# A change to a kernel

A Trainium2 kernel in Tile. Each change is traced through the code before it is run; then its result is given, and at the end why.

## The inputs

From the reference program:

~~~python
D_MODEL = 1024
BATCH = 1
SEQ = 2048
DEPTH = 1
DEC_BATCH = 8
DEC_SEQ = 8
PAST_LEN = 4096
PAGE_SIZE = 128
ATT_HEADS = 8
ATT_KV_HEADS = 2
ATT_GROUP = ATT_HEADS // ATT_KV_HEADS
ATT_HEAD_DIM = 64
ATT_WIDTH = ATT_HEADS * ATT_HEAD_DIM
KV_WIDTH = ATT_KV_HEADS * ATT_HEAD_DIM
WINDOW = 128
ATT_BLOCK = 128
ROPE_THETA = 10000.0
GLA_HEADS = 4
GLA_WIDTH = D_MODEL // 2
GLA_DV = GLA_WIDTH // GLA_HEADS
GLA_KEY_WIDTH = GLA_WIDTH // 2
GLA_DK = GLA_KEY_WIDTH // GLA_HEADS
GLA_GATE_RANK = 16
GLA_GATE_TAU = 16.0
GLA_CHUNK = 16
EPS = 1e-6
NEG = -1e30
IN_COLS = 2 * ATT_WIDTH + 2 * KV_WIDTH + 2 * GLA_KEY_WIDTH + 2 * GLA_WIDTH + GLA_GATE_RANK + 2 * D_MODEL
kernel_name = "hybrid_swa_sink_gla_parallel_adaln_step"
_drawn_inputs = setup_inputs
def setup_inputs(seed: int = 0) -> dict:
    key = jax.random.key(seed)
    ks = jax.random.split(key, 24)
    f32 = jnp.float32
    win = min(WINDOW, PAST_LEN)
    def nrm(k, shape, s=1.0):
        return jax.random.normal(k, shape, f32) * s
    return {
        'x_prompt': nrm(ks[0], (BATCH, SEQ, D_MODEL)),
        'x_sample': nrm(ks[1], (DEC_BATCH, DEC_SEQ, D_MODEL)),
        'cache_win_k': nrm(ks[2], (DEPTH, DEC_BATCH, win, ATT_KV_HEADS, ATT_HEAD_DIM)),
        'cache_win_v': nrm(ks[3], (DEPTH, DEC_BATCH, win, ATT_KV_HEADS, ATT_HEAD_DIM)),
        'state_gla': nrm(ks[4], (DEPTH, DEC_BATCH, GLA_HEADS, GLA_DK, GLA_DV)),
        'c_prompt': nrm(ks[5], (BATCH, D_MODEL)),
        'c_sample': nrm(ks[6], (DEC_BATCH, D_MODEL)),
        'norm_g': 1.0 + nrm(ks[7], (DEPTH, D_MODEL), 0.02),
        'w_ada': nrm(ks[8], (DEPTH, D_MODEL, 3 * D_MODEL), D_MODEL ** -0.5),
        'b_ada': nrm(ks[9], (DEPTH, 3 * D_MODEL), 0.02),
        'w_in': nrm(ks[10], (DEPTH, D_MODEL, IN_COLS), D_MODEL ** -0.5),
        'q_norm_g': 1.0 + nrm(ks[11], (DEPTH, ATT_HEAD_DIM), 0.02),
        'k_norm_g': 1.0 + nrm(ks[12], (DEPTH, ATT_HEAD_DIM), 0.02),
        'attn_sinks': nrm(ks[13], (DEPTH, ATT_HEADS), 0.5),
        'w_gla_gate': nrm(ks[14], (DEPTH, GLA_GATE_RANK, GLA_KEY_WIDTH), GLA_GATE_RANK ** -0.5),
        'b_gla_gate': nrm(ks[15], (DEPTH, GLA_KEY_WIDTH), 0.02),
        'gla_norm_g': 1.0 + nrm(ks[16], (DEPTH, GLA_DV), 0.02),
        'w_branch_att': nrm(ks[17], (DEPTH, ATT_WIDTH, D_MODEL), ATT_WIDTH ** -0.5),
        'w_branch_gla': nrm(ks[18], (DEPTH, GLA_WIDTH, D_MODEL), GLA_WIDTH ** -0.5),
        'w_out': nrm(ks[19], (DEPTH, D_MODEL, D_MODEL), D_MODEL ** -0.5),
    }
def setup_inputs(seed=0):
    import zlib
    import numpy as np
    out = dict(_drawn_inputs(seed))
    spreads = {}
    factors = {'q_norm_g': 200.0,
     'k_norm_g': 26.575,
     'attn_sinks': 200.0,
     'b_gla_gate': 4.985,
     'gla_norm_g': 61.586}
    for name, (base, spread) in spreads.items():
        noise = np.random.default_rng([zlib.crc32(name.encode()), seed]).standard_normal(out[name].shape)
        drawn = base * np.exp(spread * noise) if base else spread * noise
        out[name] = __import__('jax').numpy.asarray(drawn.astype(out[name].dtype))
    for name, factor in factors.items():
        out[name] = (out[name] * factor).astype(out[name].dtype)
    return out
~~~

## The kernel

This version passes the check below. Parts that the changes do not touch are left out, as marked.

~~~python
from contextlib import ExitStack, nullcontext
import numpy as np
import concourse.bass as bass
import concourse.tile as tile
from concourse import mybir
F32 = mybir.dt.float32
F32R = mybir.dt.float32r
I32 = mybir.dt.int32
AF = mybir.ActivationFunctionType
ALU = mybir.AluOpType
AX = mybir.AxisListType
PSUM = bass.MemoryType.PSUM
DRAM = bass.MemoryType.DRAM
P = 128
D = 1024
NC = 8
NPT = 16
ST = 64
EPS = 1e-6
NEG = -1e30
NB = 576
NQK = 640
NA1 = 784
SEG = {m: n for n, m in enumerate((2, 4, 8, 16, 32, 64, 128))}
def f(ap):
    return ap.bitcast(F32)
# ... lines 27 to 32 left out
def sample_view(t):
    return t.rearrange("p a d t -> p (a d t)")[:, :2 * NC * ST].rearrange("p (d a t) -> p d (a t)", d=NC, a=2)
def sample_product(nc, out, x, w, rows, cs):
    for r in rows:
        for b in range(2):
            nc.tensor.matmul(out, x[:, r], w[b][:, r, cs], start=(r == rows[0] and b == 0),
                             stop=(r == rows[-1] and b == 1))
def sample_sum(nc, dst, ps):
    nc.scalar.copy(dst, ps[ST:2 * ST])
    nc.vector.tensor_tensor(dst, ps[:ST], dst, op=ALU.add)
# ... lines 43 to 54 left out
    nc.scalar.activation(e, c, AF.Exp, scale=-1.0)
# ... lines 56 to 66 left out
    ps = pp.tile([P, 512], F32, tag="pt", name=name)
# ... lines 68 to 92 left out
            ps = pp.tile([P, 2, 9], F32, tag="pt", name=f"modT{d}")
# ... lines 94 to 99 left out
def rstd_small(k, pool, ssq, T, n, name, tag, bufs=4):
# ... lines 101 to 106 left out
def phase_a1(k, cp, dp):
    tc, nc, I, O = k.tc, k.nc, k.i, k.o
    k.h_dram = {}
    k.oa_dram = {}
    with ExitStack() as es:
        wp = es.enter_context(tc.tile_pool(name="a1w", bufs=1))
        hp = es.enter_context(tc.tile_pool(name="a1h", bufs=2))
        xp = es.enter_context(tc.tile_pool(name="a1x", bufs=2))
        rp = es.enter_context(tc.tile_pool(name="a1r", bufs=2))
        ps_d = es.enter_context(tc.tile_pool(name="a1pd", bufs=2, space=PSUM))
        ps_s = es.enter_context(tc.tile_pool(name="a1ps", bufs=3, space=PSUM))
        ps_o = es.enter_context(tc.tile_pool(name="a1po", bufs=1, space=PSUM))
        ps_t = es.enter_context(tc.tile_pool(name="a1pt", bufs=2, space=PSUM))
        whi = wp.tile([P, NC, NA1], F32R, tag="whi", name="whi")
        wlo = wp.tile([P, NC, NA1], F32R, tag="wlo", name="wlo")
        cw = es.enter_context(tc.tile_pool(name="a1c", bufs=1))
        ctx = {}
        def load(i):
            T = P if i < NPT else ST
            c = ctx[i] = {"T": T}
            c["x"] = xp.tile([P, D], F32, tag="x", name=f"x{i}", bufs=2)
            c["h"] = xp.tile([P, NC, P], F32, tag="h", name=f"h{i}", bufs=4)
            nc.sync.dma_start(c["x"][:T], I["x_prompt"][i * P:(i + 1) * P, :] if i < NPT else I["x_sample"])
            if i not in early:
                nc.sync.dma_start(c["h"][:, :, :T], I["xT_prompt"][i] if i < NPT else I["xT_sample"])
            c["trig"] = rp.tile([P, 2, 64], F32, tag="trig", name=f"trig{i}", bufs=4)
            nc.sync.dma_start(c["trig"], I["trig"][:, i])
        early = k.order1[:3]
        with tc.tile_pool(name="a1m", bufs=1) as mp:
# ... lines 136 to 138 left out
        sp = es.enter_context(tc.tile_pool(name="a1s", bufs=2, reuse_waits="tile"))
# ... lines 140 to 161 left out
                    pt = ps_o.tile([P, 4, P], F32, tag="po", name=f"pt{i}_{g}")
# ... lines 163 to 171 left out
                pt = ps_t.tile([P, 1, 512], F32, tag="pt", name=f"pt{i}")
# ... lines 173 to 182 left out
            hs = hp.tile([P, 2, NC, P], F32R, tag="hs", name=f"hs{i}")
# ... lines 184 to 205 left out
            raw = rp.tile([P, NA1], F32, tag="raw", name=f"raw{i}")
# ... lines 207 to 222 left out
            raw = rp.tile([P, NA1], F32, tag="raw", name=f"raw{i}")
            for lo, hi in ((0, 512), (512, NA1)):
                pd = ps_d.tile([P, 512], F32, tag="pd", name=f"pd{i}_{lo}")[:, :hi - lo]
# ... lines 226 to 231 left out
            sq = rp.tile([P, NQK], F32, tag="sq", name=f"sq{i}", bufs=1)
            nc.scalar.activation(sq[:T], raw[:T, 0:NQK], AF.Square)
            ss = sp.tile([P, 10], F32, tag="ss", name=f"ss{i}")
# ... lines 235 to 269 left out
            nm = sp.tile([P, n], F32, tag="nm", name=f"nm{i}")
            es_ = sp.tile([P, n], F32, tag="es", name=f"es{i}")
# ... lines 272 to 330 left out
            po = ps_o.tile([P, 4, P], F32, tag="po", name=f"po{i}")
# ... lines 332 to 334 left out
                    pt = ps_t.tile([P, 4, P], F32, tag="pt", name=f"pp{i}_{n}_{g}")
# ... lines 336 to 343 left out
            oT = sp.tile([P, 4, P], F32, tag="oT", name=f"oT{i}")
# ... lines 345 to 348 left out
        def attn_sample():
            c = ctx[NPT]
            q, kk, v, T = c["q"], c["k"], c["v"], ST
# ... lines 352 to 356 left out
            pq = ps_t.tile([P, 4, P], F32, tag="pt", name="spq")
# ... lines 358 to 373 left out
            for g in range(2):
                pt = ps_t.tile([P, 4, P], F32, tag="pt", name=f"spk{g}")
# ... lines 376 to 378 left out
            pt = ps_t.tile([P, 4, P], F32, tag="pt", name="spkn")
# ... lines 380 to 399 left out
            pt = ps_t.tile([P, 4, P], F32, tag="pt", name="spp0")
# ... lines 401 to 403 left out
            pt = ps_t.tile([P, 4, P], F32, tag="pt", name="spp1")
# ... lines 405 to 407 left out
            po = ps_o.tile([P, 4, P], F32, tag="po", name="spo")
            for kv in range(2):
                rows = slice(kv * 64, kv * 64 + 64)
# ... lines 411 to 417 left out
            oT = sp.tile([P, 4, ST], F32, tag="oT", name="soT")
            nc.scalar.copy(oT, po[:, :, :ST])
            od = dp.tile([P, 4, ST], F32, tag="od_s", name="od_s")
# ... lines 421 to 433 left out
        for fn in (front, dense):
            for i in early:
                fn(i)
        pipeline(tc, k.order1, ((front, 1, 40), (gate, 5, 0), (load, 0, 0), (a, 5, 0), (dense, 2, 120), (b, 6, 0), (rope, 3, 0)), skip=(load, front, dense))
def pipeline(tc, items, stages, skip=()):
    for n in range(len(items) + max(lag for _, lag, _ in stages)):
        for fn, lag, later in stages:
            if (3 if fn in skip else 0) <= n - lag < len(items):
                with tc.high_priority(offset=-later) if later else nullcontext():
                    fn(items[n - lag])
class G:
    def __init__(self, key, T, m0, C):
# ... lines 446 to 519 stand in the diff
            nc.vector.scalar_tensor_tensor(la, pz, 0.0, az, op0=ALU.min, op1=ALU.subtract)
            c["la"] = la
        def sums(i):
            c = ctx[i]
            T, g, la = c["T"], c["g"], c["la"]
            R = sp.tile([P, g.L + 1, 2, T], F32, tag="R", name=f"R{i}")
            K = sp.tile([P, g.L, 2, T], F32, tag="X", name=f"X{i}")
            flat = lambda ap: ap.rearrange("p j t -> p (j t)")
            nc.gpsimd.memset(K[:, :, 1, T - 1:], 0.0)
            for l, m in enumerate(g.ms[:-1] + [g.C]):
                z = seg[:, SEG[m], :2 * T]
                nc.vector.tensor_tensor_scan(flat(R[:, l]), z, flat(la), 0.0, ALU.mult, ALU.add)
                nc.vector.tensor_tensor_scan(flat(K[:, l])[:, 0:2 * T - 1][:, ::-1], flat(la)[:, 1:][:, ::-1],
                                             z[:, 1:][:, ::-1], 0.0, ALU.add, ALU.mult)
            nc.scalar.activation(R[:, :g.L], R[:, :g.L], AF.Exp, scale=1 / 16)
# ... lines 535 to 609 stand in the diff
        def levels(i):
# ... lines 611 to 617 stand in the diff
                    for j in range(2):
                        nc.tensor.matmul(pl[:T, l - l0, 2 * j:2 * j + 2, :H],
                                         Kl[:, l, j, :] if l < L - 1 else c["kT"][:, j, :T], Q[:, j, l],
                                         start=True, stop=True)
                for l in range(l0, min(L, l0 + 2)):
                    m = g.ms[l]
                    n = H // m
                    nc.vector.copy_predicated(
                        AT[:T].rearrange("p h (n s m) -> p h n s m", s=2, m=m)[:, :, :, 1, :],
                        g.mask[:T, l, :].rearrange("p (n m) -> p n m", m=m).unsqueeze(1).to_broadcast((T, 4, n, m)),
# ... lines 628 to 648 stand in the diff
                    for j in range(2):
                        nc.vector.scalar_tensor_tensor(S[:, j], st["S"][:, j], dec[:, j, 0], pS[:, j],
                                                       op0=ALU.mult, op1=ALU.add)
                st["S"] = S
                if i == NPT - 1:
# ... lines 654 to 660 stand in the diff
                    qb = sp.tile([P, 2, 8, 72], F32, tag="K", name=f"sqb{j}")
                    nc.gpsimd.memset(qb, 0.0)
                    for hh in range(2):
                        r = slice(hh * 64, hh * 64 + 64)
                        nc.vector.tensor_copy(qb[r, hh, :, 0:8], c["qx"][r, j].rearrange("p (b t) -> p b t", b=8))
                    qb = qb.rearrange("p h b t -> p h (b t)")
                    for h in (2 * j, 2 * j + 1):
                        nc.tensor.matmul(po[:T, h, :], AT[:T, h, :], v[:T, h * P:(h + 1) * P], start=True, stop=False)
# ... lines 669 to 677 stand in the diff
                    nc.gpsimd.tensor_tensor(S0[:, j], S0[:, j], dec[:, j].to_broadcast((P, 8, P)), op=ALU.mult)
                for b in range(0, 8, 2):
                    pS = ps_l.tile([P, 2, 2, P], F32, tag="l", name=f"g_ss{b}")
                    for u in range(2):
                        for h in range(4):
                            j, r = h // 2, slice(h % 2 * 64, h % 2 * 64 + 64)
                            nc.tensor.matmul(pS[r, j, u, :], km[:, b + u, h * 64:h * 64 + 64], v[:T, h * P:(h + 1) * P],
                                             start=True, stop=True, skip_group_check=True)
                    nc.vector.tensor_tensor(S0[:, :, b:b + 2], S0[:, :, b:b + 2], pS, op=ALU.add)
# ... lines 687 to 694 stand in the diff
            for h in range(4):
                nc.vector.tensor_scalar(dv[:T, h], dv[:T, h], rs[:T, h:h + 1], 1.0, op0=ALU.mult, op1=ALU.mult)
        def store(i):
            c = ctx[i]
            T, dv = c["T"], c["dv"]
# ... lines 700 to 718 stand in the diff
            raw = rp.tile([P, NC, 256], F32, tag="raw", name="r" + name)
            nc.sync.dma_start(raw, src)
            wp = wps[k.units % 3]
            e = nc.vector if k.units < 2 else nc.gpsimd
            k.units += 1
            hi = wp.tile([P, NC, 256], F32R, tag="hi", name="h" + name)
            lo = wp.tile([P, NC, 256], F32R, tag="lo", name="l" + name)
# ... lines 726 to 801 stand in the diff
                gates = {}
                for key, r0, r1 in (("p", 0, P), ("s", P, 192)):
                    if key == "p" or NPT in tl:
                        gates[key] = sp.tile([r1 - r0, 256], F32, tag="gate" + key, name=f"gate{key}{bi}_{e}")
                        nc.sync.dma_start(gates[key], k.gates[r0:r1, cs])
                for t, o0, T in zip(tl, offs, sizes):
                    src = I["x_prompt"][t * P:(t + 1) * P, cs] if t < NPT else I["x_sample"][:, cs]
# ... lines 809 to 825 stand in the diff
                    nc.sync.dma_start(dst, y[:T])
def gate_rows(k, sp, pp, dp):
    nc, I = k.nc, k.i
    k.gates = dp.tile([192, D], F32, tag="gates", name="gates")
    sel = sp.tile([P, 192], F32, tag="sel", name="sel", bufs=1)
    nc.sync.dma_start(sel, I["sel"])
    for n in range(2):
        cs = slice(n * 512, n * 512 + 512)
# ... lines 834 to 840 left out
        for c0, c1 in ((0, P), (P, 192)):
            pg = pp.tile([P, 512], F32, tag="pt", name=f"gb{n}_{c0}")
            nc.tensor.matmul(pg[:c1 - c0], sel[:, c0:c1], m, start=True, stop=True)
            gt = sp.tile([P, 512], F32, tag="oT", name=f"gate{n}_{c0}")
            nc.scalar.copy(gt[:c1 - c0], pg[:c1 - c0])
            nc.sync.dma_start(k.gates[c0:c1, cs], gt[:c1 - c0])
def build(tc, ins, outs):
    k = K(tc, ins, outs)
    nc = tc.nc
    k.order1, k.order2 = list(range(NPT)), list(range(NPT))
    k.order1.insert(13, NPT)
    k.order2.insert(14, NPT)
    with ExitStack() as es:
        cp = es.enter_context(tc.tile_pool(name="cp", bufs=1))
        dp = es.enter_context(tc.tile_pool(name="dp", bufs=1, space=DRAM))
        k.lr = cp.tile([P, 17, 17], F32, tag="lr", name="lr")
# ... lines 857 to 865 stand in the diff
    0.04216964915394783, 0.03162277862429619, 0.0237137358635664, 0.017782794311642647, 0.01333521492779255,
    0.009999999776482582, 0.007498942315578461, 0.005623413249850273, 0.0042169648222625256, 0.003162277862429619,
    0.0023713738191872835, 0.0017782794311642647, 0.0013335214462131262, 0.0010000000474974513,
    0.0007498941849917173, 0.000562341301701963, 0.00042169648804701865, 0.0003162277862429619,
# ... lines 870 to 879 left out
def prepare(inp):
# ... lines 881 to 897 left out
    a["b_adaT"] = c(x["b_ada"][0][:2048].reshape(2, NC, P).transpose(2, 0, 1))
    a["b_gate"] = c(x["b_ada"][0][2048:].reshape(1, D))
    a["norm_gT"] = c(x["norm_g"][0].reshape(NC, P).T)
    w = x["w_in"][0]
# ... lines 902 to 913 stand in the diff
    a["w_b"] = c(units(np.concatenate([x["w_branch_att"][0][perm], x["w_branch_gla"][0]], 0)))
    a["w_o"] = c(units(x["w_out"][0]))
    part = np.arange(P) % 32
    a["sel9"] = (part[:, None] == np.arange(9)[None]).astype(np.float32)
    row = np.concatenate([np.zeros(P, int), 1 + np.arange(64) // 8])
    a["sel"] = (part[:, None] == row[None]).astype(np.float32)
# ... lines 920 to 925 stand in the diff
    pos = np.concatenate([np.arange(2048), 4096 + np.arange(64) % 8, np.zeros(64)]).astype(np.float32)
    ang = (pos[:, None] * inv[None, :]).astype(np.float32)
    co, si = np.cos(ang), np.sin(ang)
    tr = np.stack([np.concatenate([co, co], 1), np.concatenate([-si, si], 1)], 1)
# ... lines 930 to 942 left out
    bl, gg, tt = r // 32, (r // 8) % 4, r % 8
# ... lines 944 to 975 left out
~~~

## The check

Each version is built for the chip and then run in the instruction-level simulator with its race detector on. The run must end, and the outputs must be finite and agree with the reference within bounds. A version can fail by a data race, a semaphore race, a deadlock, NaN or inf, wrong values, a read of memory that it has not written, or a refusal by the build. The simulator fills memory that was never written with NaN and refuses most reads of bytes that still belong to an earlier tile. Tile gives a tile its slot at its first write; tiles of one tag take their slots in the order in which the code first writes them, while other ready work may be reordered; a deadlock over slots is found when the kernel is built. The race detector takes semaphore waits and drains, with what follows from them, as order. Queue order serves between TensorE's matmuls and transposes, except in the row-tile case below; on another engine it does not order a compute instruction's write after an earlier compute instruction's read, whatever the distance. It also counts as data races, when nothing orders them, two engines on one PSUM bank and 32-partition quadrant, reads included; two matmuls from different row tiles of one tiling mode into one bank and quadrant; and two Pool instructions in which different Q7 cores both read or both write the same 16 partitions, the cores being counted from each operand's start partition. A wait on an engine's compute instruction covers its earlier compute instructions. Most reads of SBUF or PSUM bytes last written under another tensor's name are refused, padding included.

## Change 1, to the kernel above

~~~diff
--- before.py
+++ after.py
@@ -446,74 +446,80 @@
         self.key, self.T, self.H, self.C = key, T, T // 2, C
         self.ms = [m0 >> n for n in range(m0.bit_length())]
         self.L = len(self.ms)
-def phase_a2(k, cp, dp):
+def block_of(k, bi):
+    tl = k.blocks[bi]
+    sizes = [P if t < NPT else ST for t in tl]
+    N = sum(sizes)
+    offs = [int(o) for o in np.cumsum([0] + sizes)]
+    ns = 1 if N <= 512 else 2
+    return tl, sizes, offs, N, [(u * N // ns, (u + 1) * N // ns) for u in range(ns)]
+def product(nc, ps, spl, w, cs, rows, x, xr):
+    for n0, r in enumerate(rows):
+        for n, (a, b) in enumerate(((0, 0), (0, 1), (1, 0))):
+            for u, (s0, s1) in enumerate(spl):
+                nc.tensor.matmul(ps[u][:, :s1 - s0], w[a][:, r, cs:cs + P], x[:, b, xr[n0], s0:s1],
+                                 start=(n0 == 0 and n == 0), stop=(n0 == len(rows) - 1 and n == 2))
+def phase_gla(k, dp):
     tc, nc, I, O = k.tc, k.nc, k.i, k.o
     k.og_dram = {}
+    k.zm_dram = {}
+    nb = len(k.blocks)
     with ExitStack() as es:
-        wp = es.enter_context(tc.tile_pool(name="a2w", bufs=1, reuse_waits="tile"))
-        ps = lambda name, bufs: es.enter_context(tc.tile_pool(name=name, bufs=bufs, space=PSUM, reuse_waits="tile"))
-        ps_d, ps_z, ps_e, ps_t, ps_o, ps_l = ps("a2pd", 2), ps("a2pz", 1), ps("a2pe", 1), ps("a2pt", 1), ps("a2po", 1), ps("a2pl", 2)
-        whi = wp.tile([P, NC, 1024], F32R, tag="whi", name="w2hi")
-        wlo = wp.tile([P, NC, 1024], F32R, tag="wlo", name="w2lo")
-        wg = wp.tile([17, 256], F32, tag="wg", name="wg")
+        tp = lambda name, bufs, **kw: es.enter_context(tc.tile_pool(name=name, bufs=bufs, reuse_waits="tile", **kw))
+        wp, rp, hp = tp("gdw", 3), tp("gdr", 1), tp("gdh", 1)
+        qp, vp, ep, gw = tp("gdq", 2), tp("gdv", 7), tp("gde", 3), tp("gdg", 1)
+        sp = tp("gds", 1)
+        ps_d, ps_z, ps_t, ps_o, ps_l = (tp("gp" + n, m, space=PSUM) for n, m in (("d", 3), ("z", 1), ("t", 1), ("o", 1), ("l", 2)))
+        split = {}
+        def unit(bi, key, src):
+            w = wp.tile([P, 2, NC, 256], F32R, tag="w", name=f"w{bi}_{key}")
+            if bi == 0:
+                raw = rp.tile([P, NC, 256], F32, tag="raw", name=f"r_{key}")
+                nc.sync.dma_start(raw, src)
+                nc.scalar.copy(w[:, 0], raw)
+                nc.vector.tensor_tensor(w[:, 1], raw, f(w[:, 0]), op=ALU.subtract)
+                split[key] = dp.tile([P, 2, NC, 256], F32R, tag="sw_" + key, name="sw_" + key)
+                nc.sync.dma_start(f(split[key]), f(w))
+            else:
+                nc.sync.dma_start(f(w), f(split[key]))
+            return w[:, 0], w[:, 1]
+        wg = gw.tile([17, 256], F32, tag="wg", name="wg")
         nc.sync.dma_start(wg, I["w_gate"])
+        gg = gw.tile([P, 1], F32, tag="gg", name="gg")
+        nc.sync.dma_start(gg, I["gla_gT"])
+        seg = gw.tile([P, 7, 2 * P], F32, tag="seg", name="seg")
+        nc.sync.dma_start(seg, I["seg"])
+        head2 = gw.tile([P, 2], F32, tag="head2", name="head2")
+        nc.sync.dma_start(head2, I["head2"])
         def buffers(g):
             T, key = g.T, g.key
             g.mask = gw.tile([P, g.L, g.H], I32, tag="mask" + key, name="mask" + key)
             nc.sync.dma_start(g.mask[:T], I["mask" + key])
-            g.nb = 2 if T == P else 1
-            g.AT, g.Q, g.QB = [], [], []
-            for u in range(g.nb):
-                at = cw.tile([P, 4, T], F32, tag=f"AT{key}{u}", name=f"AT{key}{u}")
-                nc.gpsimd.memset(at, 0.0)
-                q = cw.tile([P, 2, g.L, 2, g.H], F32, tag=f"Q{key}{u}", name=f"Q{key}{u}")
-                nc.gpsimd.memset(q, 0.0)
-                if T == P:
-                    qb = cw.tile([P, 2, 2, T], F32, tag=f"QB{u}", name=f"QB{u}")
-                    nc.gpsimd.memset(qb, 0.0)
-                    g.QB.append(qb)
-                g.AT.append(at)
-                g.Q.append(q)
-        qp = es.enter_context(tc.tile_pool(name="a2q", bufs=2, reuse_waits="tile"))
-        hp = es.enter_context(tc.tile_pool(name="a2h", bufs=3, reuse_waits="tile"))
-        ep = es.enter_context(tc.tile_pool(name="a2e", bufs=1, reuse_waits="tile"))
-        gw = es.enter_context(tc.tile_pool(name="a2g", bufs=1, reuse_waits="tile"))
-        vp = es.enter_context(tc.tile_pool(name="a2v", bufs=2, reuse_waits="tile"))
+            g.AT = gw.tile([P, 4, T], F32, tag="AT" + key, name="AT" + key)
+            nc.gpsimd.memset(g.AT, 0.0)
+            g.Q = gw.tile([P, 2, g.L, 2, g.H], F32, tag="Q" + key, name="Q" + key)
+            nc.gpsimd.memset(g.Q, 0.0)
+            if T == P:
+                g.QB = gw.tile([P, 2, 2, T], F32, tag="QB", name="QB")
+                nc.gpsimd.memset(g.QB, 0.0)
         gp, gs = G("p", P, 64, P), G("s", ST, 4, 8)
-        for d in range(0, NC, 2):
-            w = hp.tile([P, 2, 1024], F32, tag="hs", name=f"w2_{d}", bufs=3)
-            nc.sync.dma_start(w, I["w_a2"][:, d:d + 2, :])
-            for n in range(2):
-                nc.scalar.copy(whi[:, d + n, :], w[:, n])
-                nc.gpsimd.tensor_tensor(wlo[:, d + n, :], w[:, n], f(whi[:, d + n, :]), op=ALU.subtract)
-        cw = es.enter_context(tc.tile_pool(name="a2c", bufs=1, reuse_waits="tile"))
-        gg = gw.tile([P, 1], F32, tag="gg", name="gg")
-        nc.sync.dma_start(gg, I["gla_gT"])
-        seg = ep.tile([P, 7, 2 * P], F32, tag="seg", name="seg")
-        nc.sync.dma_start(seg, I["seg"])
         buffers(gp)
         buffers(gs)
-        sp = es.enter_context(tc.tile_pool(name="a2s", bufs=2, reuse_waits="tile"))
         st = {}
-        ctx = {}
-        def load(i):
-            T = P if i < NPT else ST
-            c = ctx[i] = {"T": T, "g": gp if i < NPT else gs}
-            c["hs"] = hp.tile([P, 2, NC, P], F32R, tag="hs", name=f"g_hs{i}", bufs=3)
-            nc.sync.dma_start(f(c["hs"] if i < NPT else sample_view(c["hs"])), f(k.h_dram[i]))
+        ctx = {i: {"T": P if i < NPT else ST, "g": gp if i < NPT else gs} for i in k.order2}
         def decay(i):
             c = ctx[i]
             T = c["T"]
             pz = ps_z.tile([P, 512], F32, tag="z", name=f"g_lr{i}")
             nc.tensor.transpose(pz[:17, :T], k.lr[:T, i, :], k.ident[:T, :T])
-            lrT = vp.tile([17, P], F32, tag="lrT", name=f"lrT{i}", bufs=1)
+            lrT = sp.tile([17, P], F32, tag="lrT", name=f"lrT{i}")
             nc.scalar.copy(lrT[:, :T], pz[:17, :T])
             pz = ps_z.tile([P, 2, P], F32, tag="z", name=f"g_z{i}")
             for j in range(2):
                 nc.tensor.matmul(pz[:, j, :T], wg[:, j * P:(j + 1) * P], lrT[:, :T], start=True, stop=True)
             pz = pz[:, :, :T]
-            az = qp.tile([P, 2, T], F32, tag="az", name=f"az{i}")
-            la = qp.tile([P, 2, T], F32, tag="la", name=f"la{i}")
+            az = sp.tile([P, 2, T], F32, tag="az", name=f"az{i}")
+            la = sp.tile([P, 2, T], F32, tag="la", name=f"la{i}", bufs=2)
             nc.scalar.activation(az, pz, AF.Abs)
             nc.scalar.activation(az, az, AF.Exp, scale=-1.0)
             nc.scalar.activation(az, az, AF.Ln, bias=1.0)
@@ -535,75 +541,43 @@
             nc.scalar.activation(R[:, g.L], la, AF.Exp, scale=1 / 16)
             nc.scalar.activation(K, K, AF.Exp, scale=1 / 16)
             c.update(R=R, K=K)
-        def project(i):
-            c = ctx[i]
-            T, hs = c["T"], c["hs"]
-            pd = [ps_d.tile([P, 512], F32, tag="pd", name=f"g_pd{i}_{u}") for u in range(2)]
-            q = qp.tile([P, 256], F32, tag="q", name=f"g_q{i}")
-            kk = qp.tile([P, 256], F32, tag="k", name=f"g_k{i}")
-            v = vp.tile([P, 512], F32, tag="v", name=f"g_v{i}", bufs=3)
-            if i == NPT:
-                for u in range(2):
-                    sample_product(nc, pd[u], sample_view(hs), (whi, wlo), range(NC), slice(u * 512, u * 512 + 512))
-                sample_sum(nc, q[:T], pd[0][:, 0:256])
-                nc.gpsimd.tensor_scalar(q[:T], q[:T], 0.125, 1.0, op0=ALU.mult, op1=ALU.mult)
-                sample_sum(nc, kk[:T], pd[0][:, 256:512])
-                sample_sum(nc, v[:T], pd[1])
-            else:
-                for u in range(2):
-                    for d in range(NC):
-                        for n, (a, b) in enumerate(((0, 0), (0, 1), (1, 0))):
-                            nc.tensor.matmul(pd[u], hs[:, a, d, :], (whi, wlo)[b][:, d, u * 512:u * 512 + 512],
-                                             start=(d == 0 and n == 0), stop=(d == NC - 1 and n == 2))
-                nc.scalar.activation(q, pd[0][:, 0:256], AF.Copy, scale=0.125)
-                nc.scalar.copy(kk, pd[0][:, 256:512])
-                nc.scalar.copy(v, pd[1])
-            c.update(q=q, k=kk, v=v)
         def operands(i):
             c = ctx[i]
-            T, g, q, kk, v, R, K = c["T"], c["g"], c["q"], c["k"], c["v"], c["R"], c["K"]
+            T, g, qkT, v, R, K = c["T"], c["g"], c["qkT"], c["v"], c["R"], c["K"]
             L = g.L
-            pt = ps_t.tile([P, 512], F32, tag="t", name=f"g_t{i}")
-            for n, s in enumerate((q, kk)):
-                for j in range(2):
-                    c0 = (n * 2 + j) * P
-                    nc.tensor.transpose(pt[:, c0:c0 + T], s[:T, j * P:(j + 1) * P], k.ident[:T, :T])
-            qkT = sp.tile([P, 2, 2, P], F32, tag="qkT", name=f"qkT{i}")
-            pt4 = pt.rearrange("p (a b c) -> p a b c", a=2, b=2)
-            nc.scalar.copy(qkT[:, 1, :, :T], pt4[:, 1, :, :T])
-            nc.scalar.copy(qkT[:, 0, :, :T], pt4[:, 0, :, :T])
             Kl = sp.tile([P, L - 1, 2, T], F32, tag="K", name=f"K{i}")
-            nc.gpsimd.tensor_tensor(Kl, qkT[:, 1:2, :, :T].to_broadcast((P, L - 1, 2, T)), K[:, :L - 1], op=ALU.mult)
-            Q = g.Q[i % g.nb]
+            nc.gpsimd.tensor_tensor(Kl, qkT[:, 1:2].to_broadcast((P, L - 1, 2, T)), K[:, :L - 1], op=ALU.mult)
+            Q = g.Q
             right = lambda ap, m: ap.rearrange("p g (n s m) -> p g n s m", s=2, m=m)[:, :, :, 1, :]
             for l, m in enumerate(g.ms):
                 for j in range(2):
                     r = slice(j * 64, j * 64 + 64)
                     nc.vector.tensor_tensor(
-                        Q[r, :, l, j, :].rearrange("p g (n m) -> p g n m", m=m), right(qkT[r, 0, :, :T], m),
+                        Q[r, :, l, j, :].rearrange("p g (n m) -> p g n m", m=m), right(qkT[r, 0], m),
                         right(R[r, l if m > 1 else L], m), op=ALU.mult)
             if i < NPT:
-                qb = g.QB[i % g.nb]
                 for j in range(2):
                     r = slice(j * 64, j * 64 + 64)
-                    nc.gpsimd.tensor_tensor(qb[r, :, j, :], qkT[r, 0], R[r, L - 1], op=ALU.mult)
+                    nc.gpsimd.tensor_tensor(g.QB[r, :, j, :], qkT[r, 0], R[r, L - 1], op=ALU.mult)
             else:
-                c["qx"] = sp.tile([P, 2, T], F32, tag="qx", name=f"qx{i}", bufs=1)
-                nc.vector.tensor_tensor(c["qx"], qkT[:, 0, :, :T], R[:, L - 1], op=ALU.mult)
+                c["qx"] = sp.tile([P, 2, T], F32, tag="qx", name=f"qx{i}")
+                nc.vector.tensor_tensor(c["qx"], qkT[:, 0], R[:, L - 1], op=ALU.mult)
             dec = sp.tile([P, 2, T // g.C, 1], F32, tag="dec", name=f"dec{i}", bufs=3)
             nc.scalar.copy(dec, R[:, L - 1].rearrange("p j (n m) -> p j n m", m=g.C)[:, :, :, g.C - 1:])
-            kdT = sp.tile([P, 2, T], F32, tag="kdT", name=f"kdT{i}", bufs=1)
-            nc.gpsimd.tensor_tensor(kdT, qkT[:, 1, :, :T], K[:, L - 1], op=ALU.mult)
-            pk = ps_e.tile([P, 2, P], F32, tag="e", name=f"g_kd{i}")
+            kdT = sp.tile([P, 2, T], F32, tag="kdT", name=f"kdT{i}")
+            nc.gpsimd.tensor_tensor(kdT, qkT[:, 1], K[:, L - 1], op=ALU.mult)
+            pr = sp.tile([P, 2, T], F32, tag="pr", name=f"pr{i}")
+            nc.gpsimd.tensor_tensor(pr, qkT[:, 0], qkT[:, 1], op=ALU.mult)
+            pk = ps_z.tile([P, 512], F32, tag="z", name=f"g_kd{i}")
             for j in range(2):
-                nc.tensor.transpose(pk[:T, j, :], kdT[:, j, :], k.ident)
-            kd = sp.tile([P, 256], F32, tag="kd", name=f"kd{i}")
-            nc.scalar.copy(kd[:T], pk[:T].rearrange("p a b -> p (a b)"))
+                nc.tensor.transpose(pk[:T, j * P:(j + 1) * P], kdT[:, j, :], k.ident)
+            for j in range(2):
+                nc.tensor.matmul(pk[:T, 256 + 2 * j:258 + 2 * j], pr[:, j, :], head2, start=True, stop=True)
+            kd = sp.tile([P, 256], F32, tag="kd", name=f"kd{i}", bufs=2)
             dg = sp.tile([P, 4], F32, tag="dg", name=f"dg{i}")
-            pr = sp.tile([P, 256], F32, tag="pr", name=f"pr{i}", bufs=1)
-            nc.gpsimd.tensor_tensor(pr[:T], q[:T], kk[:T], op=ALU.mult)
-            nc.vector.reduce_sum(dg[:T], pr[:T].rearrange("p (h d) -> p h d", h=4), axis=AX.X)
-            dv = sp.tile([P, 4, P], F32, tag="dv", name=f"dv{i}")
+            nc.scalar.copy(kd[:T], pk[:T, :256])
+            nc.scalar.copy(dg[:T], pk[:T, 256:260])
+            dv = sp.tile([P, 4, P], F32, tag="dv", name=f"dv{i}", bufs=2)
             nc.gpsimd.tensor_tensor(dv[:T], v[:T].rearrange("p (h d) -> p h d", h=4),
                                     dg[:T].unsqueeze(2).to_broadcast((T, 4, P)), op=ALU.mult)
             c.update(Kl=Kl, Q=Q, kT=qkT[:, 1], dv=dv, kd=kd, dec=dec)
@@ -611,7 +585,7 @@
             c = ctx[i]
             T, g, Kl, Q = c["T"], c["g"], c["Kl"], c["Q"]
             L, H = g.L, g.H
-            AT = c["AT"] = g.AT[i % g.nb]
+            AT = g.AT
             for l0 in range(0, L, 2):
                 pl = ps_l.tile([P, 2, 4, 64], F32, tag="l", name=f"g_l{i}_{l0}")
                 for l in range(l0, min(L, l0 + 2)):
@@ -628,21 +602,21 @@
                         pl[:T, l - l0, :, :H].rearrange("p h (n m) -> p h n m", m=m))
         def output(i):
             c = ctx[i]
-            T, g, dec, kd, v, AT, dv = c["T"], c["g"], c["dec"], c["kd"], c["v"], c["AT"], c["dv"]
+            T, g, dec, kd, v, dv = c["T"], c["g"], c["dec"], c["kd"], c["v"], c["dv"]
+            AT = g.AT
             po = ps_o.tile([P, 4, P], F32, tag="o", name=f"g_o{i}")
             if i < NPT:
                 first = "S" not in st
-                qb = g.QB[i % g.nb]
                 for h in range(4):
                     if not first:
-                        nc.tensor.matmul(po[:, h, :], qb[:, h // 2, h % 2, :], st["S"][:, h // 2, :], start=True, stop=False)
+                        nc.tensor.matmul(po[:, h, :], g.QB[:, h // 2, h % 2, :], st["S"][:, h // 2, :], start=True, stop=False)
                     nc.tensor.matmul(po[:, h, :], AT[:, h, :], v[:, h * P:(h + 1) * P], start=first, stop=True)
                 pS = ps_t.tile([P, 2, P], F32, tag="t", name=f"g_s{i}")
                 for h in range(4):
                     j, r = h // 2, slice(h % 2 * 64, h % 2 * 64 + 64)
                     nc.tensor.matmul(pS[r, j, :], kd[:, h * 64:h * 64 + 64], v[:, h * P:(h + 1) * P],
                                      start=True, stop=True, skip_group_check=True)
-                S = sp.tile([P, 2, P], F32, tag="S", name=f"S{i}")
+                S = sp.tile([P, 2, P], F32, tag="S", name=f"S{i}", bufs=2)
                 if first:
                     nc.vector.tensor_copy(S, pS)
                 else:
@@ -654,7 +628,9 @@
                     for j in range(2):
                         nc.sync.dma_start(O["pg"][2 * j:2 * j + 2].rearrange("h k v -> (h k) v"), S[:, j])
             else:
-                S0 = hp.tile([P, 2, 8, P], F32, tag="hs", name="S0", bufs=3)
+                both = wp.tile([P, 2, 8, 256], F32, tag="w", name="S0km")
+                S0 = both[:, 0].rearrange("p b (j v) -> p j b v", j=2)
+                km = both[:ST, 1]
                 for j in range(2):
                     nc.sync.dma_start(S0[:, j], I["s0"][:, 2 * j:2 * j + 2].rearrange("b h k v -> (h k) b v"))
                 for j in range(2):
@@ -669,9 +645,8 @@
                         for b in range(8):
                             nc.tensor.matmul(po[:T, h, :], qb[:, h % 2, b * 64:b * 64 + 64], S0[:, j, b, :],
                                              start=False, stop=(b == 7))
-                bm = sp.tile([ST, 8], F32, tag="bm", name="bm", bufs=1)
+                bm = sp.tile([ST, 8], F32, tag="bm", name="bm")
                 nc.sync.dma_start(bm, I["bmask"])
-                km = hp.tile([ST, 8, 256], F32, tag="hs", name="km", bufs=3)
                 nc.gpsimd.tensor_tensor(km, kd[:T].unsqueeze(1).to_broadcast((T, 8, 256)),
                                         bm.unsqueeze(2).to_broadcast((T, 8, 256)), op=ALU.mult)
                 for j in range(2):
@@ -687,8 +662,8 @@
                 for j in range(2):
                     nc.sync.dma_start(O["sg"][:, 2 * j:2 * j + 2].rearrange("b h k v -> (h k) b v"), S0[:, j])
             nc.vector.tensor_tensor(dv[:T], po[:T], dv[:T], op=ALU.add)
-            sq = sp.tile([P, P], F32, tag="sq", name=f"g_sq{i}", bufs=1)
-            ss = sp.tile([P, 4], F32, tag="ss", name=f"g_ssq{i}")
+            sq = sp.tile([P, P], F32, tag="sq", name=f"g_sq{i}")
+            ss = sp.tile([P, 4], F32, tag="ss", name=f"g_ssq{i}", bufs=2)
             for h in range(4):
                 nc.scalar.activation(sq[:T], dv[:T, h], AF.Square, accum_out=ss[:T, h:h + 1])
             rs = rstd_small(k, sp, ss, T, P, f"g_rs{i}", "rs")
@@ -700,19 +675,82 @@
             pt = ps_t.tile([P, 4, P], F32, tag="t", name=f"g_ot{i}")
             for h in range(4):
                 nc.tensor.transpose(pt[:, h, :T], dv[:T, h], k.ident[:T, :T])
-            oT = sp.tile([P, 4, P], F32, tag="oT", name=f"g_oT{i}", bufs=1)
+            oT = sp.tile([P, 4, P], F32, tag="oT", name=f"g_oT{i}")
             nc.scalar.activation(oT[:, :, :T], pt[:, :, :T], AF.Copy, scale=gg[:, 0:1])
             od = dp.tile([P, 4, T], F32, tag=f"og{i}", name=f"og{i}")
             nc.sync.dma_start(od, oT[:, :, :T])
             k.og_dram[i] = od
-        pipeline(tc, k.order2, ((store, 5, 0), (output, 4, 0), (levels, 3, 0), (load, 0, 0), (operands, 2, 0), (decay, 0, 0), (sums, 1, 0), (project, 1, 60)))
-def phase_de(k, blocks):
+        lags = ((store, 5), (output, 4), (levels, 3), (operands, 2), (decay, 0), (sums, 1))
+        steps = iter(range(len(k.order2) + 5))
+        def step():
+            n = next(steps, None)
+            for fn, lag in lags if n is not None else ():
+                if 0 <= n - lag < len(k.order2):
+                    fn(k.order2[n - lag])
+        R8 = list(range(NC))
+        def psum(name, spl):
+            return [ps_d.tile([P, 512], F32, tag="ps", name=f"{name}_{u}") for u in range(len(spl))]
+        for bi in range(nb):
+            tl, sizes, offs, N, spl = block_of(k, bi)
+            h = hp.tile([P, 2, NC, NB], F32R, tag="h", name=f"d_h{bi}")
+            for t, o0, T in zip(tl, offs, sizes):
+                for u in range(2):
+                    hd = k.h_dram[t][:, u] if t < NPT else k.h_dram[t][:, :, u * T:u * T + T]
+                    nc.sync.dma_start(f(h[:, u, :, o0:o0 + T]), f(hd))
+            if bi == 0:
+                step()
+                step()
+            qk = qp.tile([P, 2, 2, NB], F32, tag="qk", name=f"qk{bi}")
+            for n in range(2):
+                w = unit(bi, f"g{n}", I["w_g"][n])
+                for j in range(2):
+                    ps = psum(f"g{bi}_{n}{j}", spl)
+                    product(nc, ps, spl, w, j * P, R8, h, R8)
+                    for u, (s0, s1) in enumerate(spl):
+                        nc.scalar.activation(qk[:, n, j, s0:s1], ps[u][:, :s1 - s0], AF.Copy, scale=(0.125, 1.0)[n])
+            v = [vp.tile([P, 512], F32, tag="v", name=f"g_v{t}") for t in tl]
+            if NPT in tl:
+                hs = hp.tile([P, NC, 2 * ST], F32R, tag="hs", name="g_hs")
+                nc.sync.dma_start(f(hs), f(k.h_dram[NPT]))
+            for n in range(2):
+                w = unit(bi, f"g{2 + n}", I["w_g"][2 + n])
+                for t, o0, vt in zip(tl, offs, v):
+                    ps = ps_d.tile([P, 512], F32, tag="ps", name=f"v{t}_{n}")[:, :256]
+                    cs = slice(n * 256, n * 256 + 256)
+                    if t < NPT:
+                        for d in R8:
+                            for m, (a, b) in enumerate(((0, 0), (0, 1), (1, 0))):
+                                nc.tensor.matmul(ps, h[:, a, d, o0:o0 + P], w[b][:, d, :], start=(d == 0 and m == 0),
+                                                 stop=(d == NC - 1 and m == 2))
+                        nc.scalar.copy(vt[:, cs], ps)
+                    else:
+                        sample_product(nc, ps, hs, w, R8, slice(0, 256))
+                        sample_sum(nc, vt[:ST, cs], ps)
+            for t, o0, T, vt in zip(tl, offs, sizes, v):
+                ctx[t].update(qkT=qk[:, :, :, o0:o0 + T], v=vt)
+            at = (0, 6, 12, 18) if bi < nb - 1 else (0, 4, 8, 11, 14, 17, 20, 22)
+            zm = k.zm_dram[bi] = dp.tile([24, P, N], F32, tag=f"zm{bi}", name=f"zm{bi}")
+            for n in range(24):
+                if n in at:
+                    step()
+                if n % 2 == 0:
+                    key, src = (f"z{n // 2}", I["w_z"][n // 2]) if n < 8 else (f"m{n // 2 - 4}", I["w_m"][n // 2 - 4])
+                    w = unit(bi, key, src)
+                ps = psum(f"zm{bi}_{n}", spl)
+                product(nc, ps, spl, w, n % 2 * P, R8, h, R8)
+                ev = ep.tile([P, NB], F32, tag="ev", name=f"ev{bi}_{n}")
+                for u, (s0, s1) in enumerate(spl):
+                    nc.scalar.copy(ev[:, s0:s1], ps[u][:, :s1 - s0])
+                nc.sync.dma_start(zm[n], ev[:, :N])
+        for _ in range(6):
+            step()
+def phase_out(k):
     tc, nc, I, O = k.tc, k.nc, k.i, k.o
     with ExitStack() as es:
         tp = lambda name, bufs, **kw: es.enter_context(tc.tile_pool(name=name, bufs=bufs, reuse_waits="tile", **kw))
-        hp, rp, sp = tp("deh", 1), tp("der", 2), tp("des", 2)
+        rp, sp = tp("der", 2), tp("des", 2)
         wps = [tp(f"dew{n}", 1) for n in range(3)]
-        bp, s2 = tp("deb", 1), tp("det", 2)
+        op, mp_ = tp("deo", 1), tp("dem", 1)
         pse, psl = tp("depa", 3, space=PSUM), tp("depb", 5, space=PSUM)
         k.units = 0
         def unit(name, src):
@@ -726,76 +764,54 @@
             nc.scalar.copy(hi, raw)
             e.tensor_tensor(lo, raw, f(hi), op=ALU.subtract)
             return hi, lo
-        for bi, tl in enumerate(blocks):
-            sizes = [P if t < NPT else ST for t in tl]
-            N = sum(sizes)
-            offs = np.cumsum([0] + sizes)
-            ns = 1 if N <= 512 else 2
-            spl = [(u * N // ns, (u + 1) * N // ns) for u in range(ns)]
-            h = hp.tile([P, 2, NC, NB], F32R, tag="h", name=f"d_h{bi}")
-            o = bp.tile([P, 2, NC, NB], F32R, tag="o", name=f"d_o{bi}")
-            m = bp.tile([P, 2 * NC * NB], F32R, tag="m", name=f"d_m{bi}")
+        def split(hi, lo, src):
+            nc.scalar.copy(hi, src)
+            nc.vector.tensor_tensor(lo, src, f(hi), op=ALU.subtract)
+        for bi in range(len(k.blocks)):
+            tl, sizes, offs, N, spl = block_of(k, bi)
+            zm = k.zm_dram[bi]
+            o = op.tile([P, 2, NC, NB], F32R, tag="o", name=f"d_o{bi}")
+            m = mp_.tile([P, 2 * NC * NB], F32R, tag="m", name=f"d_m{bi}")
             np_ = N if NPT not in tl else N - ST
             mp = m[:, :2 * NC * np_].rearrange("p (a d t) -> p a d t", a=2, d=NC)
             ms = m[:, 2 * NC * np_:2 * NC * N].rearrange("p (d a t) -> p d a t", a=2, d=NC)
-            def product(name, pp, w, cs, rows, x, xr):
-                ps = [pp.tile([P, 512], F32, tag="ps", name=f"{name}_{u}") for u in range(ns)]
-                for n0, r in enumerate(rows):
-                    for n, (a, b) in enumerate(((0, 0), (0, 1), (1, 0))):
-                        for u, (s0, s1) in enumerate(spl):
-                            nc.tensor.matmul(ps[u][:, :s1 - s0], w[a][:, r, cs:cs + P], x[:, b, xr[n0], s0:s1],
-                                             start=(n0 == 0 and n == 0), stop=(n0 == len(rows) - 1 and n == 2))
-                return ps
-            def split(hi, lo, src):
-                nc.scalar.copy(hi, src)
-                nc.vector.tensor_tensor(lo, src, f(hi), op=ALU.subtract)
-            R8 = list(range(8))
-            for zu in range(4):
-                w = unit(f"z{bi}_{zu}", I["w_z"][zu])
-                if zu == 0:
-                    for t, o0, T in zip(tl, offs, sizes):
-                        for u in range(2):
-                            hd = k.h_dram[t][:, u] if t < NPT else k.h_dram[t][:, :, u * T:u * T + T]
-                            nc.sync.dma_start(f(h[:, u, :, o0:o0 + T]), f(hd))
-                for c in range(2):
-                    zc = zu * 2 + c
-                    od = k.oa_dram if zc < 4 else k.og_dram
-                    orw = sp.tile([P, NB + 32], F32, tag="orw", name=f"orw{bi}_{zc}", bufs=3)
-                    for t, o0, T in zip(tl, offs, sizes):
-                        nc.sync.dma_start(orw[:, o0:o0 + T], od[t][:, zc % 4])
-                    ps = product(f"z{bi}_{zc}", pse, w, c * P, R8, h, R8)
-                    for u, (s0, s1) in enumerate(spl):
-                        n = s1 - s0
-                        sg = sp.tile([P, 512], F32, tag="sg", name=f"sg{bi}_{zc}_{u}")
-                        nc.scalar.activation(sg[:, :n], ps[u][:, :n], AF.Sigmoid)
-                        nc.vector.tensor_tensor(sg[:, :n], ps[u][:, :n], sg[:, :n], op=ALU.mult)
-                        nc.vector.tensor_tensor(sg[:, :n], sg[:, :n], orw[:, s0:s1], op=ALU.mult)
-                        split(o[:, 0, zc, s0:s1], o[:, 1, zc, s0:s1], sg[:, :n])
-            for dj2 in range(4):
-                for c in range(2):
-                    dj = dj2 * 2 + c
-                    wm = unit(f"m{bi}_{dj}", I["w_m"][dj])
-                    pa = product(f"ma{bi}_{dj}", pse, wm, 0, R8, h, R8)
-                    pg = product(f"mg{bi}_{dj}", pse, wm, P, R8, h, R8)
-                    sa, sg = [], []
-                    for src, dst, nm in ((pa, sa, "sa"), (pg, sg, "sgg")):
-                        for u, (s0, s1) in enumerate(spl):
-                            t = s2.tile([P, 512], F32, tag=nm, name=f"{nm}{bi}_{dj}_{u}")
-                            nc.scalar.activation(t[:, :s1 - s0], src[u][:, :s1 - s0], AF.Sigmoid)
-                            dst.append(t)
-                    if c == 0:
-                        wb = unit(f"b{bi}_{dj2}", I["w_b"][dj2])
-                    qa = product(f"qa{bi}_{dj}", psl, wb, c * P, [0, 1, 2, 3], o, [0, 1, 2, 3])
-                    qg = product(f"qg{bi}_{dj}", psl, wb, c * P, [4, 5, 6, 7], o, [4, 5, 6, 7])
-                    for u, (s0, s1) in enumerate(spl):
-                        n = s1 - s0
-                        nc.vector.tensor_tensor(sa[u][:, :n], qa[u][:, :n], sa[u][:, :n], op=ALU.mult)
-                        nc.vector.tensor_tensor(sg[u][:, :n], qg[u][:, :n], sg[u][:, :n], op=ALU.mult)
-                        nc.vector.tensor_tensor(sa[u][:, :n], sa[u][:, :n], sg[u][:, :n], op=ALU.add)
-                        e = min(s1, np_)
-                        split(mp[:, 0, dj, s0:e], mp[:, 1, dj, s0:e], sa[u][:, :e - s0])
-                        if s1 > np_:
-                            split(ms[:, dj, 0], ms[:, dj, 1], sa[u][:, np_ - s0:n])
+            for zc in range(8):
+                od = k.oa_dram if zc < 4 else k.og_dram
+                z = sp.tile([P, NB], F32, tag="z", name=f"z{bi}_{zc}", bufs=3)
+                nc.sync.dma_start(z[:, :N], zm[zc])
+                orw = sp.tile([P, NB], F32, tag="orw", name=f"orw{bi}_{zc}", bufs=3)
+                for t, o0, T in zip(tl, offs, sizes):
+                    nc.sync.dma_start(orw[:, o0:o0 + T], od[t][:, zc % 4])
+                sg = sp.tile([P, NB], F32, tag="sg", name=f"sg{bi}_{zc}")
+                nc.scalar.activation(sg[:, :N], z[:, :N], AF.Sigmoid)
+                nc.vector.tensor_tensor(z[:, :N], z[:, :N], orw[:, :N], op=ALU.mult)
+                nc.vector.tensor_tensor(sg[:, :N], sg[:, :N], z[:, :N], op=ALU.mult)
+                split(o[:, 0, zc, :N], o[:, 1, zc, :N], sg[:, :N])
+            for dj in range(8):
+                gates = []
+                for s in range(2):
+                    t = sp.tile([P, NB], F32, tag=f"s{s}", name=f"s{s}_{bi}_{dj}")
+                    nc.sync.dma_start(t[:, :N], zm[8 + 2 * dj + s])
+                    nc.scalar.activation(t[:, :N], t[:, :N], AF.Sigmoid)
+                    gates.append(t)
+                if dj % 2 == 0:
+                    wb = unit(f"b{bi}_{dj // 2}", I["w_b"][dj // 2])
+                sums = []
+                for s in range(2):
+                    ps = [psl.tile([P, 512], F32, tag="ps", name=f"q{s}{bi}_{dj}_{u}") for u in range(len(spl))]
+                    rows = list(range(4 * s, 4 * s + 4))
+                    product(nc, ps, spl, wb, dj % 2 * P, rows, o, rows)
+                    sums.append(ps)
+                for u, (s0, s1) in enumerate(spl):
+                    n = s1 - s0
+                    sa, sg = gates[0][:, s0:s1], gates[1][:, s0:s1]
+                    nc.vector.tensor_tensor(sa, sums[0][u][:, :n], sa, op=ALU.mult)
+                    nc.vector.tensor_tensor(sg, sums[1][u][:, :n], sg, op=ALU.mult)
+                    nc.vector.tensor_tensor(sa, sa, sg, op=ALU.add)
+                    e = min(s1, np_)
+                    split(mp[:, 0, dj, s0:e], mp[:, 1, dj, s0:e], sa[:, :e - s0])
+                    if s1 > np_:
+                        split(ms[:, dj, 0], ms[:, dj, 1], sa[:, np_ - s0:n])
             for e in range(4):
                 w = unit(f"e{bi}_{e}", I["w_o"][e])
                 cs = slice(e * 256, e * 256 + 256)
@@ -809,17 +825,17 @@
                     dst = O["yp"][t * P:(t + 1) * P, cs] if t < NPT else O["ys"][:, cs]
                     x = sp.tile([P, 256], F32, tag="x", name=f"d_x{t}_{e}", bufs=3)
                     nc.sync.dma_start(x[:T], src)
-                    ps = (pse, psl)[t % 2].tile([P, 512], F32, tag="ps", name=f"e{t}_{e}")
+                    ps = pse.tile([P, 512], F32, tag="ps", name=f"e{t}_{e}")
                     gt = gates["p" if t < NPT else "s"]
                     y = sp.tile([P, 256], F32, tag="y", name=f"d_y{t}_{e}", bufs=3)
                     if t < NPT:
-                        for r in R8:
+                        for r in range(NC):
                             for n, (a, b) in enumerate(((0, 0), (0, 1), (1, 0))):
                                 nc.tensor.matmul(ps[:, :256], mp[:, a, r, o0:o0 + T], w[b][:, r, :],
                                                  start=(r == 0 and n == 0), stop=(r == 7 and n == 2))
                         nc.vector.tensor_tensor(y, ps[:, :256], gt, op=ALU.mult)
                     else:
-                        sample_product(nc, ps[:, :256], ms.rearrange("p d a t -> p d (a t)"), w, R8, slice(0, 256))
+                        sample_product(nc, ps[:, :256], ms.rearrange("p d a t -> p d (a t)"), w, list(range(NC)), slice(0, 256))
                         sample_sum(nc, y[:T], ps[:, :256])
                         nc.vector.tensor_tensor(y[:T], y[:T], gt[:T], op=ALU.mult)
                     nc.vector.tensor_tensor(y[:T], y[:T], x[:T], op=ALU.add)
@@ -857,9 +873,10 @@
         nc.gpsimd.memset(k.lr, 1.0)
         nc.scalar.preload_act_table_set("natural_log_exp_and_others")
         prologue(k, cp)
+        k.blocks = [[0, 1, 2, 3], [4, 5, 6, 7], [8, 9, 10, 11], [12, 13, 14, 15, NPT]]
         phase_a1(k, cp, dp)
-        phase_a2(k, cp, dp)
-        phase_de(k, [[0, 1, 2, 3], [4, 5, 6, 7], [8, 9, 10, 11], [12, 13, 14, 15, NPT]])
+        phase_gla(k, dp)
+        phase_out(k)
 INV_FREQ = [
     1.0, 0.7498942017555237, 0.5623413324356079, 0.4216965138912201, 0.3162277638912201, 0.23713736236095428,
     0.17782793939113617, 0.1333521455526352, 0.10000000149011612, 0.07498941570520401, 0.05623412877321243,
@@ -902,12 +919,12 @@
     o = np.cumsum([0, 512, 128, 128, 512, 256, 256, 512, 16, 512, 1024, 1024])
     s = {n: w[:, o[j]:o[j + 1]] for j, n in enumerate(["q", "k", "v", "za", "qg", "kg", "vg", "lr", "zg", "ma", "mg"])}
     rows = lambda m: m.reshape(-1, P, m.shape[1]).transpose(1, 0, 2)
+    units = lambda m: m.reshape(NC, P, -1, 256).transpose(2, 1, 0, 3)
     a["w_a1"] = c(rows(np.concatenate([s["q"], s["k"], s["v"], s["lr"]], 1)))
-    a["w_a2"] = c(rows(np.concatenate([s["qg"], s["kg"], s["vg"]], 1)))
+    a["w_g"] = c(units(np.concatenate([s["qg"], s["kg"], s["vg"]], 1)))
     a["w_gate"] = c(np.concatenate([x["w_gla_gate"][0], x["b_gla_gate"]], 0))
     a["gla_gT"] = c(x["gla_norm_g"][0].reshape(P, 1))
     perm = np.arange(512).reshape(2, 4, 64).transpose(1, 0, 2).reshape(512)
-    units = lambda m: m.reshape(NC, P, -1, 256).transpose(2, 1, 0, 3)
     a["w_z"] = c(units(np.concatenate([s["za"][:, perm], s["zg"]], 1)))
     mag = np.stack([s["ma"].reshape(D, 8, P), s["mg"].reshape(D, 8, P)], 2).reshape(D, 2048)
     a["w_m"] = c(units(mag))
@@ -920,6 +937,7 @@
     a["sel"][9] = 1
     a["maskp"], a["masks"] = _masks(P, 64), _masks(64, 4)
     a["seg"] = c(np.broadcast_to(np.stack([np.arange(2 * P) % m > 0 for m in SEG]), (P, 7, 2 * P)).astype(np.float32))
+    a["head2"] = (np.arange(P)[:, None] // 64 == np.arange(2)[None]).astype(np.float32)
     a["bmask"] = (np.arange(64)[:, None] // 8 == np.arange(8)[None]).astype(np.float32)
     a["ident"] = np.eye(P, dtype=np.float32)
     inv = np.array(INV_FREQ, np.float32)
~~~

### Trace

1. Diff in order.
   - `block_of` and `product` are lifted out of the last phase.
   - `phase_gla` replaces `phase_a2`: new pools (`gdw` 3, `gdr`, `gdh`, `gdq` 2, `gdv` 7, `gde` 3, `gdg`, `gds` 1) and PSUM d3, z1, t1, o1, l2.
   - `unit` caches split weights in DRAM; `head2` is a new input.
   - `AT`, `Q` and `QB` go from two buffers to one.
   - `decay` tiles move to `sp`; `project` is gone.
   - `operands` takes `qkT` from `qk`, and `pk` moves to tag `z`.
   - `S0` and `km` share a tile of tag `w`.
   - `step()` replaces `pipeline`, mixed with the block loop; z and m products go to DRAM `zm`.
   - `phase_out` reads `zm`.
   - `prepare` adds `w_g` and `head2`.

2. PSUM count. `phase_gla` takes 3+1+1+1+2 = 8 banks. `phase_out` takes 3+5 = 8. The Trainium skill's PSUM page gives 8 banks of 2 KiB per partition, and every tile here is at most 2 KiB. Both fit.

3. SBUF, `phase_gla`, per partition:
   - `gdw` 3×16384 = 49152; `gdr` 8192.
   - `gdh` 36864+4096 = 40960; `gdq` 2×9216 = 18432.
   - `gdv` 14336; `gde` 6912.
   - `gdg` about 24200 (seg 7168, Qp 7168, AT 2048, QB 2048, masks, wg and the small ones).
   - `gds` about 38900 (R 8192, X 7168, K 6144, dv 4096 and the rest).

   The sum is about 201,100 bytes, 196 KiB, against roughly 208 KiB usable. `cp` holds `lr` (1156 bytes), the identity and prologue tiles that are left out, so the full total cannot be formed. No overflow follows from the printed lines.

4. Is the work scheduled before its inputs? `step()` runs twice in block 0 before `qk`. Step 0 has decay(0); step 1 has decay(1) and sums(0). Operands first appear at step 2, after `ctx[t].update(qkT=..., v=...)`. Blocks 1 and 2 run steps 6–9 and 10–13, with operands up to positions 7 and 11. Block 3 runs steps 14–21, 22 steps in all, and 17+5 = 22 are needed. Every tile has its `qkT` and `v` in time.

5. `gdv` with 7 slots: at block 3's start, steps through 13 have output positions up to 9. Positions 10 and 11 are live, plus five new tiles, 7 in all. It just fits.

6. `pk` on tag `z`: columns 0–255 hold transposes and 256–259 hold `pr` by `head2`, all evacuated by `scalar.copy`. `head2` selects the 64-row half, so column 2j+h is the diagonal sum for head 2j+h. This replaces `reduce_sum` correctly. `pr` is written for T columns and M = T, so the rows read are written ones.

7. Single buffers. In step n the code order is store(n-5), output(n-4), levels(n-3), operands(n-2), decay(n), sums(n-1).
   - `Q`: operands(i) at step i+2, read by levels(i) at step i+3 before operands(i+1). Sound.
   - `AT`: levels(i) at i+3, output(i) at i+4 before levels(i+1). Sound.
   - `QB`: operands(i) writes it at step i+2 and output(i) reads it at step i+4. But operands(i+1) at step i+3 writes the same `g.QB[r, :, j, :]`.

   First trips: step 3 writes QB for tile 1, step 4 writes tile 2 after output(0), and step 5's output(1) reads tile 2's QB. The removed `g.QB[i % g.nb]` with `nb = 2` kept these apart. Tile orders the read after both writes, so there is no race, but the inter-chunk term uses the next tile's query: finite wrong `po`. This is a real fault if the build gets that far.

8. `sp` went from 2 slots to 1 by default. R and X: operands(n-2) precedes sums(n-1) in the step, so one slot serves. `la` and `kd` keep 2. `dv` keeps 2, as earlier, and its release through store uses tag `t`, from which operands has now gone.

9. Tag `K`, now one slot. Its writers are `Kl` in operands and `qb` in the sample branch of output (`tag="K", name=f"sqb{j}"`). `order2` has `NPT` at position 14, tile 14 at 15 and tile 15 at 16.
   - Step 17: operands(position 15) writes `Kl` of tile 14 into the only slot.
   - Step 18: output(NPT) first, then levels(tile 14), which reads that `Kl`.

   So `qb` for j=0 (`nc.gpsimd.memset(qb, 0.0)`) needs the slot while its holder's reader stands later in the code. Can levels(tile 14) run ahead, as other ready work may?

10. levels(tile 14) first writes `pl` of tag `l`, 2 slots. In output(NPT), `pS` tiles `g_ss0`, `g_ss2`, `g_ss4`, `g_ss6` also have tag `l` and come earlier in the code. First writes of a tag keep code order, so `g_l14_0` comes after `g_ss6`. `g_ss0` and `g_ss2` may take the two slots; `g_ss4` needs one released.

11. The release of `g_ss0` needs `tensor_tensor(S0[:, :, b:b + 2], S0[:, :, b:b + 2], pS, op=ALU.add)`. That follows `S0[:, j] *= dec` on gpsimd, which overwrites `S0` after the output matmuls that read `S0[:, j, b, :]` with `qb[:, h % 2, ...]`. Those matmuls need `qb`.

    The ring: `qb` waits for `Kl` of tile 14; its release waits for levels(tile 14); those wait for tag `l` after `g_ss4` and `g_ss6`; these wait for the adds into `S0`; the adds wait for the `qb` matmuls. It closes.

12. Did the earlier version escape for a visible reason? It had the same lags and order, but tag `K` had 2 slots: `Kl` of the sample tile is released by levels(NPT) at step 17, so `qb` took that slot, and `sqb1` could follow `sqb0` into it. With one slot no free one exists. Priority does not help, since order within a tag is fixed.

13. Remaining places.
    - `S0km` takes a `w` slot in turn with weight units; each unit's readers precede it or are independent of step 18.
    - `zm` is written as `ev[:, :N]` and read as `z[:, :N]` and `t[:, :N]`, with matching indices: 0–7 for z, 8+2·dj+s for m, whose column order ma, mg matches `mag`.
    - `sample_sum` writes `vt[:ST, cs]` from a [128, 256] slice, and `hs` has layout [P, NC, 128] as in `h_dram[NPT]`.

    No further fault shows.

14. Forecast: two faults stand. The QB overwrite would give wrong values at run time. The slot ring over `K` and `l` at step 18 does not depend on the schedule and is met while the kernel is built, so it comes first. The build is expected to report a deadlock.

Verdict before the run: it deadlocks (chance of passing: 3 in 100).

### Result

The version deadlocked.

~~~text
DeadlockException: Deadlock detected!
Tile sqb0_10699 (needed by I-10700, InstMemset from kernel.py::638) is waiting for a slot of tag 'K' of pool 'gds' (bufs=1); all of that tag's slots are held by K14_10467.
Tile g_ss4_10768 (needed by I-10769, InstMatmult from kernel.py::659) is waiting for a slot of tag 'l' of pool 'gpl' (bufs=2); all of that tag's slots are held by g_ss0_10748, g_ss2_10758.
Tile dv15_10862 (needed by I-10863, InstTensorTensor from kernel.py::581) is waiting for a slot of tag 'dv' of pool 'gds' (bufs=2); all of that tag's slots are held by dv14_10500, dv16_10215.
Tile g_o14_11039 (needed by I-11040, InstMatmult from kernel.py::612) is waiting for a slot of tag 'o' of pool 'gpo' (bufs=1); all of that tag's slots are held by g_o16_10695.
If the tiles on a line above must be live at the same time, raise bufs= for their tag or give some of them another tag.
  line 985, in kernel: with tile.TileContext(nc, schedule_with_timeline_sim=True) as tc:
~~~

## Trying a fix

Steps 9 to 12 found this: sqb0 waits for tag K of gds (bufs=1), held by K14; g_ss4 waits for tag l, held by g_ss0 and g_ss2. The dv15 and g_o14 lines follow from it. Step 7's QB overwrite is independent, needs two buffers, and is mended too.

~~~diff
--- before.py
+++ after.py
@@ -501,6 +501,7 @@
             nc.gpsimd.memset(g.Q, 0.0)
             if T == P:
-                g.QB = gw.tile([P, 2, 2, T], F32, tag="QB", name="QB")
-                nc.gpsimd.memset(g.QB, 0.0)
+                g.QB = [gw.tile([P, 2, 2, T], F32, tag=f"QB{u}", name=f"QB{u}") for u in range(2)]
+                for qb in g.QB:
+                    nc.gpsimd.memset(qb, 0.0)
         gp, gs = G("p", P, 64, P), G("s", ST, 4, 8)
         buffers(gp)
@@ -559,5 +560,5 @@
                 for j in range(2):
                     r = slice(j * 64, j * 64 + 64)
-                    nc.gpsimd.tensor_tensor(g.QB[r, :, j, :], qkT[r, 0], R[r, L - 1], op=ALU.mult)
+                    nc.gpsimd.tensor_tensor(g.QB[i % 2][r, :, j, :], qkT[r, 0], R[r, L - 1], op=ALU.mult)
             else:
                 c["qx"] = sp.tile([P, 2, T], F32, tag="qx", name=f"qx{i}")
@@ -610,5 +611,5 @@
                 for h in range(4):
                     if not first:
-                        nc.tensor.matmul(po[:, h, :], g.QB[:, h // 2, h % 2, :], st["S"][:, h // 2, :], start=True, stop=False)
+                        nc.tensor.matmul(po[:, h, :], g.QB[i % 2][:, h // 2, h % 2, :], st["S"][:, h // 2, :], start=True, stop=False)
                     nc.tensor.matmul(po[:, h, :], AT[:, h, :], v[:, h * P:(h + 1) * P], start=first, stop=True)
                 pS = ps_t.tile([P, 2, P], F32, tag="t", name=f"g_s{i}")
@@ -635,5 +636,5 @@
                     nc.sync.dma_start(S0[:, j], I["s0"][:, 2 * j:2 * j + 2].rearrange("b h k v -> (h k) b v"))
                 for j in range(2):
-                    qb = sp.tile([P, 2, 8, 72], F32, tag="K", name=f"sqb{j}")
+                    qb = rp.tile([P, 2, 8, 72], F32, tag="raw", name=f"sqb{j}")
                     nc.gpsimd.memset(qb, 0.0)
                     for hh in range(2):
~~~

Tag raw of gdr serves weights only in block 0, so its 8192 bytes are free at step 18 and hold the 4608 bytes of sqb0, then sqb1. The wait on K14 disappears. Alternating QB keeps a query until output(i), which precedes operands(i+2). The second QB adds 2048 bytes, for about 203,200 in all; the left-out tiles of cp likely fit. dv15 can wait for store of tile 16. A hidden race or wrong value remains the main risk. Chance of passing: 80 in 100.

The patched version passed the check.

The run confirms that the build finds no ring and that the simulated run keeps every bound; the patched version was not run on a chip. The patch cures the faults for the check. It keeps one slot for tag `K`, but gives up the single `QB`, for 2048 bytes. `sqb0` and `sqb1` share one slot, now of tag `raw`, as they shared the one slot of `K` in change 1. No run tested the `QB` hunks alone. The printed code shows no further place to mend.

## Why change 1 failed

The deciding rule comes from the check's terms: tiles of one tag are first written in code order, whatever else may be reordered. The original kernel had the same order of functions in a step, but two slots of tag `K`, so `sqb0` could follow the sample tile's `Kl`, which `levels(NPT)` had already released. For `QB`, a tile read two steps after its write needs a second buffer, which `g.QB[i % g.nb]` supplied.

On a chip. The build stops while the instructions are being ordered, so no program exists and nothing reaches a chip.

The trace in hindsight. The forecast was right. Steps 9 to 11 decided it, and the message prints two of the waits; the link through `S0`, and the place of `g_l14_0` after `g_ss6`, are read from the code.

Step 7's second fault, tile 2's query written into `QB` before `output(1)` reads it, stands in the code, but the build stopped before it could show. The patched version does not have it, and no run shows it alone. Step 3 left the SBUF total open; the patched version was built with 2048 bytes more in `gdg`, so the space is enough. The pass of the patched version also bears out step 13, which found no further fault in the remaining places.

To carry over. When a pool's default `bufs` is cut, list every writer of each tag, rare branches included. Check that no new holder must wait for a reader that stands later in code and itself waits, for a slot or a result, on this branch. When buffers that alternate become one, check that each tile's last read comes before the next tile's write in code order.
